# A change to a kernel

A Trainium2 kernel in raw Bass. Each change is traced through the code before it is run; then its result is given, and at the end why.

## The inputs

From the reference program:

~~~python
D_MODEL = 1024
BATCH = 1
SEQ = 512
DEPTH = 2
D_FF = 2816
DN_ALPHA = (2.0 * DEPTH) ** 0.25
DN_BETA = (8.0 * DEPTH) ** -0.25
LN_EPS = 1e-5
N_MOD = 9
RG_WIDTH = D_MODEL
RG_BLOCKS = 16
RG_BLOCK = RG_WIDTH // RG_BLOCKS
CONV_W = 4
RG_C = 8.0
GLA_HEADS = 4
GLA_DK = (D_MODEL // 2) // GLA_HEADS
GLA_DV = D_MODEL // GLA_HEADS
GLA_RANK = 16
GLA_TAU = 16.0
GLA_CHUNK = 64
EVEN_SPLITS = (RG_WIDTH, RG_WIDTH, GLA_HEADS * GLA_DK, GLA_HEADS * GLA_DK,
               GLA_HEADS * GLA_DV, GLA_HEADS * GLA_DV, GLA_RANK)
EVEN_OFFSETS = tuple(int(o) for o in np.cumsum(EVEN_SPLITS)[:-1])
EVEN_IN = sum(EVEN_SPLITS)
EVEN_MIX = RG_WIDTH + GLA_HEADS * GLA_DV
MLA_HEADS = 8
MLA_NOPE = 128
MLA_ROPE = 64
MLA_V = 128
MLA_Q_RANK = 256
MLA_KV_RANK = 128
MLA_QBLOCK = 128
ROPE_THETA = 10000.0
ODD_IN = MLA_Q_RANK + MLA_KV_RANK + MLA_ROPE
N_EVEN = (DEPTH + 1) // 2
N_ODD = DEPTH // 2
F32 = jnp.float32
GRID_W = 64
CTX_LEN = 256
HEAD_DIM = 64
D_CONV = 512
CONV_K = 31
def setup_inputs(seed=0):
    out = dict(first_inputs(seed))
    for name, value in second_inputs(seed + 1).items():
        if name != "x":
            out[name + "_2"] = value
    return out
def setup_inputs(seed=0):
    import zlib
    import numpy as np
    out = dict(_drawn_inputs(seed))
    spreads = {}
    factors = {'mod_b': 5.251,
     'conv_b': 7.623,
     'rg_ba': 8.0,
     'rg_bx': 8.0,
     'gla_wa2': 3.562,
     'gla_ba': 8.0,
     'gla_norm_g': 8.0,
     'q_norm_g': 8.0,
     'kv_norm_g': 8.0,
     'ctx_2': 4.102,
     'norm_g_2': 8.0,
     'b_ada_2': 5.991,
     'conv_b_2': 8.0,
     'cln_g_2': 8.0,
     'cln_b_2': 8.0,
     'na_q_norm_2': 8.0,
     'na_k_norm_2': 8.0,
     'na_rpb_2': 8.0,
     'wa_q_norm_2': 8.0,
     'wa_k_norm_2': 8.0,
     'wa_sink_2': 8.0}
    for name, (base, spread) in spreads.items():
        noise = np.random.default_rng([zlib.crc32(name.encode()), seed]).standard_normal(out[name].shape)
        drawn = base * np.exp(spread * noise) if base else spread * noise
        out[name] = jnp.asarray(drawn.astype(out[name].dtype))
    for name, factor in factors.items():
        out[name] = (out[name] * factor).astype(out[name].dtype)
    return out
~~~

## The kernel

This version passes the check below. Parts that the changes do not touch are left out, as marked.

~~~python
from contextlib import ExitStack
import numpy as np
import concourse.bass as bass
from concourse import mybir
F32 = mybir.dt.float32
F32R = mybir.dt.float32r
I32 = mybir.dt.int32
ALU = mybir.AluOpType
ACT = mybir.ActivationFunctionType
D = 1024
S = 512
NT = 8
LN_EPS = 1e-5
EPS = 1e-6
ALPHA = 4.0 ** 0.25
# ... lines 16 to 22 stand in the diff
    ("conv2_w", 248), ("conv2_b", 8), ("cln_g", 8), ("cln_b", 8), ("na_q", 2), ("na_k", 2), ("wa_q", 2),
    ("wa_k", 2), ("sink", 16), ("freq", 1),
]
CONST = [("ones", 128), ("bones", 128), ("rax", 128), ("ident", 128), ("rmla", 128), ("cmask", 512),
# ... lines 27 to 34 left out
CONST_AT, NCONST = places(CONST)
class Lin:
    def __init__(self, name, tensor, idx, mgs, kt, k0, mt, kch, split, low, toks):
        self.name, self.tensor, self.idx, self.mgs, self.kt, self.k0 = name, tensor, idx, list(mgs), kt, k0
# ... lines 39 to 42 left out
    def first(self, m):
        return self.slab0 + (m // self.mt) * len(self.cuts)
    def ahead(self, m):
        last, n = self.first(m) + len(self.cuts) - 1, self.first(m)
# ... lines 47 to 66 left out
        self.slot, self.before = None, None
# ... lines 68 to 98 left out
    for k0 in (0, 4):
# ... lines 100 to 204 left out
        assert key not in self.at, key
# ... lines 206 to 224 left out
def _build(nc, a, out, ctx):
    te, ve, se, ge, sy = nc.tensor, nc.vector, nc.scalar, nc.gpsimd, nc.sync
    ev = Events(nc, ctx)
    at, newest = ev.at, ev.newest
    def sig(*key):
        return ev.count_up(1, key)
    def dsig(*key):
        return ev.count_up(16, key)
    def prev(engine):
        return newest[engine]
    def close(engine, phase):
        at[(engine + "_end", phase)] = newest[engine]
    def sb(name, n, dt=F32):
        return ctx.enter_context(nc.sbuf_tensor(name, [128, n], dt))
    cols = sb("cols", NCOL)
    const = sb("const", NCONST)
    modc = sb("modc", 144)
# ... lines 242 to 248 stand in the diff
        base = o0 // 8 * 8
        key = (base, o1, dt == F32R)
        if key not in cuts:
            i = len(cuts)
            with ExitStack() as inner:
                if base:
                    inner.enter_context(nc.sbuf_tensor(f"before{i}", [128, base], F32))
                cuts[key] = inner.enter_context(nc.sbuf_tensor(f"cut{i}", [128, o1 - base], dt))
        return cuts[key][:, o0 - base:o1 - base]
    def ar(o0, o1):
        return cut(o0, o1, F32)
    def rr(o0, o1):
        return cut(o0, o1, F32R)
    PS = [ctx.enter_context(nc.psum_tensor(f"ps{i}", [128, 512], F32)) for i in range(8)]
    def col(name, i=0, n=1):
        return cols[:, COL_AT[name][0] + i:COL_AT[name][0] + i + n]
    def con(name, i=0, n=None):
        o, w = CONST_AT[name]
        return const[:, o + i:o + i + (w if n is None else n)]
    def region(off, nt, n):
        return ar(off, off + nt * n).rearrange("p (t n) -> p t n", n=n)
# ... lines 270 to 273 left out
    def epsc(v):
        return small[:, 0:1] if v == LN_EPS else small[:, 1:2]
    ones, ident, one_col = con("ones"), con("ident"), small[:, 2:3]
# ... lines 277 to 284 left out
    first = [ar(F0 + 2 * D * t, F0 + 2 * D * (t + 1)) for t in range(8)]
# ... lines 286 to 298 left out
    QT, KT, VT, LR = region(F0, 4, 512), region(F0 + 2048, 4, 512), region(F0 + 4096, 4, 1024), region(F0 + 8192, 4, 512)
# ... lines 300 to 307 left out
    CQ = region(F0, 4, 512)
    QN = region(F0 + 2048, NT, 512)
    QP = region(F0 + 6144, 4, 512)
    KN = region(F0 + 8192, NT, 512)
    VM = region(F0 + 12288, 4, 1024)
    posb = ar(F0 + 16384, F0 + 16896).bitcast(I32)
    UT = [ar(23040 + 512 * i, 23040 + 512 * (i + 1)) for i in range(16)]
# ... lines 315 to 322 left out
    AG = region(P0 + 4 * CPW, 4, 768)
    Y = region(P0, NT, 768)
    P1 = P0 + 6324
    NQ, NK, NV = region(P1, 4, 768), region(P1 + 3072, 4, 768), region(P1 + 6144, 6, 512)
# ... lines 327 to 341 stand in the diff
        return UH[:, k, g[0]:g[1]], UL[:, k, g[0]:g[1]]
# ... lines 343 to 380 left out
    def sp_linear(name):
        L = LIN[name]
# ... lines 383 to 412 left out
        for _ in range(n):
# ... lines 414 to 436 left out
    bank_until, turn, bank, kept = [None] * 8, [0], {}, set()
    def pe_take(until):
        while turn[0] % 8 in kept:
            turn[0] += 1
        b = turn[0] % 8
        turn[0] += 1
        if bank_until[b] is not None:
            te.wait_ge(*(yield bank_until[b]))
        bank_until[b] = until
        return b
    def pe_weights(n):
        te.wait_ge(*(yield low_of(n) if SLABS[n].lin.split else raw_of(n)))
    def pe_linear(name, x, groups, until, ready, after=None, beside=None):
        L = LIN[name]
# ... lines 451 to 477 left out
    def pe_linear_tok(name, x, until, ready, ncol=256, c0s=(0,)):
# ... lines 479 to 520 left out
    def nothing(m):
        return
        yield
    def pe_sum(parts, lhs, n, until, key):
        b = bank[key] = yield from pe_take(until)
        for i, (t, ready) in enumerate(parts):
# ... lines 527 to 544 left out
        for i, (v, key) in enumerate(((cb, "d_cb"), (cb2, "d_c2"), (cc, "d_cc"))):
# ... lines 546 to 561 left out
        se.activation(e, e, ACT.Exp, scale=-1.0).then_inc(*sig("a_lam", 1))
# ... lines 563 to 606 left out
        ve.scalar_tensor_tensor(out=q, in0=p, scalar=2.0, in1=q, op0=ALU.mult, op1=ALU.add).then_inc(*sig("v_lam", 7))
# ... lines 608 to 621 left out
        name, tile0, _ = [x for x in ffn_parts(l, f, half) if x[1] <= tile][-1]
# ... lines 623 to 809 left out
    def dve_ln(tag, h, m, last=4):
# ... lines 811 to 876 left out
        for k0 in (0, 4):
# ... lines 878 to 991 left out
        for k0 in (0, 4):
# ... lines 993 to 1023 left out
        for k0 in (0, 4):
# ... lines 1025 to 1171 left out
            ve.tensor_tensor_scan(bc, con("cmask"), LR[:, h, :], 0.0, ALU.mult, ALU.add).then_inc(*sig("v_bc", h))
# ... lines 1173 to 1245 left out
    def pe_rope(i, x, ready, n, r):
        b = bank["p_rp", i] = yield from pe_take(("v_rp0", i))
        te.wait_ge(*(yield ready))
# ... lines 1249 to 1260 left out
    def mla_jobs():
        out = []
        for h in range(8):
            r = slice(64 * (h % 2), 64 * (h % 2) + 64)
# ... lines 1265 to 1272 stand in the diff
        for name in ab("oi"):
            after = (lambda m: pe_ln(u, "B") if m == 0 else nothing(m)) if name[-1] == "A" else None
# ... lines 1275 to 1288 left out
    def act_odd():
# ... lines 1290 to 1305 left out
        for i in range(2):
            se.wait_ge(*(yield "p_cs", i))
            se.activation(TA[2 + i], PS[bank["p_cs", i]][:, :], ACT.Sqrt, bias=epsc(LN_EPS),
                          scale=D / (256, 128)[i]).then_inc(*sig("a_cstd", i))
# ... lines 1310 to 1370 left out
    def pool_odd():
# ... lines 1372 to 1374 left out
        for t in range(NT):
            ge.wait_ge(*(yield "a_oh", t))
            ge.tensor_tensor(UL[:, t, :], QN[:, t, :], UH[:, t, :].bitcast(F32), ALU.subtract).then_inc(*sig("g_ol", t))
        yield from pool_tail(("oo",), "o", (1, 2))
    def sp_odd():
        for name in ab("oi"):
            yield from sp_linear(name)
        sy.wait_ge(*(yield "v_x", "f10", 0))
# ... lines 1383 to 1418 stand in the diff
        for i in range(n + 3):
# ... lines 1420 to 1488 stand in the diff
    def act_ctx():
# ... lines 1490 to 1522 left out
    def act_mod(l, key, src, n, off, o):
# ... lines 1524 to 1527 left out
        for t in range(NT):
            se.wait_ge(*(yield "v_rn", key, t))
            se.activation(NH[:, t, off:off + n], t512[o + t % 2][:, 0:n], ACT.Identity, bias=adac[:, i + 24 * l + t:i + 24 * l + t + 1],
                          scale=ca[:, t:t + 1]).then_inc(*sig("a_nh", key, t))
# ... lines 1532 to 1536 left out
        ve.scalar_tensor_tensor(out=ca, in0=ad[:, 8:16], scalar=1.0, in1=col("norm_g", 8 * l, 8), op0=ALU.add,
                                op1=ALU.mult).then_inc(*sig("v_ca", key))
# ... lines 1539 to 1561 left out
    def nready(l, both):
        def ready(k, gi):
# ... lines 1564 to 1569 left out
    def pe_head_sums(key, groups, o):
        for gi, g in enumerate(groups):
            n = g[1] - g[0]
# ... lines 1573 to 1595 stand in the diff
            for gi, g in enumerate(groups):
                n = g[1] - g[0]
# ... lines 1598 to 1604 stand in the diff
                ve.wait_ge(*(yield "p_hb", key, t, gi))
                xt = x[:, t, g[0]:g[1]]
                ve.scalar_tensor_tensor(out=xt, in0=xt, scalar=gcol, in1=PS[bank["p_hb", key, t, gi]][:, 0:g[1] - g[0]],
# ... lines 1608 to 1611 left out
    def act_wk_norm(l, gi):
        n0, n1 = GR[gi]
        se.wait_ge(*(yield "p_hb", ("wq", l), 3, 0))
# ... lines 1615 to 1618 left out
        se.activation(t512[0][:, 0:n1 - n0], WK[:, 0, n0:n1], ACT.Square).then_inc(*sig("a_wsq", l, gi))
        se.wait_ge(*(yield "p_ws", l, gi))
        se.activation(t512[1][:, 0:n1 - n0], PS[bank["p_ws", l, gi]][:, 0:n1 - n0], ACT.Sqrt, bias=epsc(EPS),
                      scale=1.0 / 64).then_inc(*sig("a_wstd", l, gi))
# ... lines 1623 to 1628 left out
        ve.scalar_tensor_tensor(out=WK[:, 0, n0:n1], in0=WK[:, 0, n0:n1], scalar=gq[:, 3:4], in1=r, op0=ALU.mult,
                                op1=ALU.mult).then_inc(*sig("v_wn", l, gi))
# ... lines 1631 to 1640 left out
    def dve_taps(l, n, tiles_made=4):
        plan = taps_of(l)
        for _ in range(n):
            if taps_done[l] >= len(plan) or plan[taps_done[l]][0] >= tiles_made:
                return
            t, c0, w, h0, j0 = plan[taps_done[l]]
            taps_done[l] += 1
            o = AG[:, t, h0:h0 + w]
            for j in range(j0, min(j0 + 4, 31)):
                x, c = CP[:, t, c0 + j:c0 + j + w], col("conv2_w", 124 * l + 4 * j + t)
                if j == 0:
                    ve.wait_ge(*(yield "v_cp", l, t, 0))
                    ve.tensor_scalar(o, x, c, col("conv2_b", 4 * l + t), ALU.mult, ALU.add).then_inc(*sig("v_tap", l, t, h0, j))
                else:
                    ve.wait_ge(*prev("v"))
                    ve.scalar_tensor_tensor(out=o, in0=x, scalar=c, in1=o, op0=ALU.mult, op1=ALU.add).then_inc(*sig("v_tap", l, t, h0, j))
# ... lines 1657 to 1703 left out
    def dve_conv_norm(l):
        for c0, n, h0, g in spans(l):
# ... lines 1706 to 1710 left out
            ve.reciprocal(t512[2][:, 0:n], t512[2][:, 0:n]).then_inc(*sig("v_cr", l, h0))
            ve.wait_ge(*prev("v"))
            for t in range(4):
# ... lines 1714 to 1716 left out
                ve.tensor_tensor(o, o, t512[2][:, 0:n], ALU.mult).then_inc(*sig("v_cn2", l, h0, t))
    def act_branch(l, tag, groups, close_to):
        def epilogue(m):
            for gi, g in enumerate(groups):
# ... lines 1721 to 1725 left out
                se.activation(t512[i][:, 0:n], PS[bank[(tag, l), m, gi]][:, 0:n], ACT.Silu).then_inc(*sig("a_gate", tag, l, m, gi))
                se.wait_ge(*(yield "v_bp", tag, l, m, gi))
# ... lines 1728 to 1733 stand in the diff
                ve.wait_ge(*(yield "a_gate", tag, l, m, gi))
                tb = t512[i][:, 0:n]
# ... lines 1736 to 1761 left out
    def dve_merge(l, i, ms, groups):
        for m in ms:
# ... lines 1764 to 1775 left out
            yield from dve_linear(("merge", l, i, m), nothing)
            yield from dve_linear(("proj", l, i, m), epilogue)
    def pool_merge(l, i, ms):
# ... lines 1779 to 1818 stand in the diff
            yield from pe_rms(key, 512 if key[0] == "x" else 256, 0 if key[0] == "x" else 5)
# ... lines 1820 to 1825 left out
# ... lines 1826 to 1848 stand in the diff
        yield from pe_wk_norm(l, 1)
        yield from pe_merge(l, 1, [3], QG, ready)
        for t in range(4):
            yield from pe_rope((l, t), WQ[:, t, 0:512], ("v_hn", ("wq", l), t, 0), 512, con("rax"))
            yield from pe_merge(l, 1, [4 + t], QG, ready)
# ... lines 1854 to 1860 stand in the diff
        yield from pe_linear(("wo", l), nrhs, QG, lambda m, gi: ("v_out", l, m, gi), lambda k, gi: [(("v_yl", "g_yl2")[k % 2], l, k)])
    def act_second(l):
        QG, full = groups_of(l), l == 0
        nq = QG[-1][1]
        for key in sums_of(l):
            x = key[0] == "x"
            if l == 0:
                ready = lambda t: ("v_x", "f11", "B", t)
            else:
                ready = lambda t: ("v_out", 0, t, 0 if x else 1)
# ... lines 1871 to 1873 left out
        def glu(m):
            if m % 2:
                t = m // 2
                se.wait_ge(*(yield "p_mm", ("glu", l), m))
                for gi, (c0, n, h0, g) in enumerate(spans(l)):
                    if t >= 2:
                        se.wait_ge(*(yield "v_cp", l, t - 2, gi))
                    se.activation(t512[2 * gi + t % 2][:, 0:n], PS[bank[("glu", l), m, gi]][:, 0:n], ACT.Sigmoid).then_inc(*sig("a_glu", l, t, gi))
        def to(dst, name, kind, groups, fn=ACT.Copy):
# ... lines 1883 to 1888 left out
        def tok(name, dst, ncol, d0, kind):
            yield from act_slabs(LIN[name].ahead(0))
            for t in range(6):
                se.wait_ge(*(yield "p_mm", name, t, 0))
                se.activation(dst[:, t, d0:d0 + ncol], PS[bank[name, t, 0]][:, 0:ncol], ACT.Copy).then_inc(*sig(*kind, t))
# ... lines 1894 to 1896 left out
        yield from act_linear(("nk", l), to(NK, ("nk", l), "a_nk", GR))
        se.wait_ge(*(yield "v_cp", l, 3, len(QG) - 1))
# ... lines 1899 to 1907 stand in the diff
            se.wait_ge(*(yield "v_b0", l, t))
            se.activation(BH[:, t, 0:nq], BF[t % 2][:, 0:nq], ACT.Copy).then_inc(*sig("a_bh0", l, t))
# ... lines 1910 to 1913 left out
        yield from act_linear(("wq", l), to(WQ, ("wq", l), "a_wq", QG))
# ... lines 1915 to 1921 stand in the diff
        yield from act_wk_norm(l, 0)
# ... lines 1923 to 1929 stand in the diff
        se.wait_ge(*(yield "p_end", ("merged", l)))
        for m in range(NT):
            se.wait_ge(*(yield "v_y", l, 2, m, len(QG) - 1))
            se.activation(NH[:, m, 0:nq], Y[:, m, 0:nq], ACT.Copy).then_inc(*sig("a_yh2", l, m))
        yield from act_linear(("wo", l), nothing)
    def dve_second(l):
        QG, full = groups_of(l), l == 0
# ... lines 1937 to 1939 left out
        for i, nme in enumerate(("na_q", "na_k", "wa_q", "wa_k")):
            ve.tensor_scalar(gq[:, i:i + 1], col(nme, l), 0.125 if i % 2 == 0 else 1.0, None, ALU.mult).then_inc(*sig("v_gq", l, i))
# ... lines 1942 to 1965 left out
        yield from dve_linear(("nk", l), taps(3))
# ... lines 1967 to 1978 stand in the diff
# ... lines 1979 to 1992 left out
# ... lines 1993 to 1999 stand in the diff
# ... lines 2000 to 2004 left out
        for t in range(4):
            yield from dve_rope((l, t), WQ[:, t, 0:512], 512, con("cosx"), con("sinx"), t512[2], t512[3])
# ... lines 2007 to 2013 stand in the diff
# ... lines 2014 to 2024 left out
        QG = groups_of(l)
# ... lines 2026 to 2046 left out
    def sp_second(l):
        for name in (("glu", l), ("nq", l), ("nk", l), ("nv", l, 0), ("nv", l, 1)):
# ... lines 2049 to 2058 stand in the diff
            yield from sp_linear(("proj", l, 0, m))
        for name in (("ngate", l), ("wq", l), ("wk", l), ("wv", l)):
# ... lines 2061 to 2154 left out
def _consts():
# ... lines 2156 to 2180 left out
    out["sinx"][:] = np.sin(ang)
# ... lines 2182 to 2191 stand in the diff
    j = np.arange(64)[:, None]
# ... lines 2193 to 2234 left out
    kv = g["w_kv_up"][0].reshape(128, 8, 256)
# ... lines 2236 to 2281 left out
    build(nc, aps, out)
# ... lines 2283 to 2289 stand in the diff
    out = nc.dram_tensor("out_x", (D, S), F32, kind="ExternalOutput").ap()
# ... lines 2291 to 2294 left out
~~~

## The check

Each version is built for the chip and then run in the instruction-level simulator with its race detector on. The run must end, and the outputs must be finite and agree with the reference within bounds. A version can fail by a data race, a semaphore race, a deadlock, NaN or inf, wrong values, a read of memory that it has not written, or a refusal by the build. The simulator fills memory that was never written with NaN and refuses most reads of bytes that still belong to an earlier tile.

## Change 1, to the kernel above

~~~diff
--- before.py
+++ after.py
@@ -16,7 +16,7 @@
 NEG = -1e30
 NRAW = 3
 MRING = 3
-ARENA = 49000
+ARENA = 52800
 COLS = [
     ("mod_b", 144), ("ln_g", 48), ("ln_b", 48), ("conv_w", 32), ("conv_b", 8), ("rg_ba", 8), ("rg_bx", 8),
     ("rg_lam", 8), ("gla_ba", 4), ("gla_g", 2), ("q_g", 2), ("kv_g", 1), ("norm_g", 16), ("b_ada", 48),
@@ -242,7 +242,7 @@
     adac = sb("adac", 96)
     deriv = sb("deriv", 144)
     small = sb("small", 4)
-    st = sb("st", 16)
+    st = sb("st", 32)
     cuts = {}
     def cut(o0, o1, dt):
         assert o1 <= ARENA, (o0, o1)
@@ -327,15 +327,16 @@
     BH, BL = rregion(P1 + 3072, 4, 768)
     SG = region(P1 + 6144, 4, 768)
     Z0 = P1 + 9216
-    WQ, WK, WV = region(P1, 4, 768), region(Z0 + 4096, 1, 768), region(Z0 + 4864, 6, 128)
-    SBUFS = [ar(Z0 + 768 * i, Z0 + 768 * (i + 1)) for i in range(3)]
-    PBUFS = [ar(Z0 + 768 * i, Z0 + 768 * (i + 1)) for i in range(3, 5)]
-    tt_sb = ar(Z0 + 3840, Z0 + 5632)
-    assert Z0 + 5632 <= ARENA
-    t512 = [ar(Z0 + 512 * i, Z0 + 512 * (i + 1)) for i in range(11)]
+    SBUFS = [region(Z0 + 1536 * i, 2, 768) for i in range(3)]
+    PBUFS = [region(Z0 + 1536 * i, 2, 768) for i in range(3, 5)]
+    Z1 = Z0 + 7680
+    tt_sb = [ar(Z1, Z1 + 1792), ar(13312, 13312 + 1792)]
+    assert Z1 + 1792 <= ARENA
+    WQ, WK, WV = region(P1, 4, 768), region(Z1, 1, 768), region(Z1 + 768, 6, 128)
+    t512 = [ar(Z0 + 512 * i, Z0 + 512 * (i + 1)) for i in range(15)]
     BF = [ar(Z0 + 768 * i, Z0 + 768 * (i + 1)) for i in range(2)]
-    sel = [const[:, CONST_AT["rmla"][0] + 8 * t:CONST_AT["rmla"][0] + 8 * t + 8] for t in range(4)]
-    back = [const[0:8, CONST_AT["cmask"][0] + 128 * t:CONST_AT["cmask"][0] + 128 * t + 128] for t in range(4)]
+    sel = const[:, CONST_AT["rmla"][0]:CONST_AT["rmla"][0] + 32]
+    back = [const[32 * t:32 * t + 32, CONST_AT["cmask"][0]:CONST_AT["cmask"][0] + 128] for t in range(4)]
     gq = deriv[:, 96:100]
     GR = [(0, 512), (512, 768)]
     def urhs(k, g):
@@ -1265,8 +1266,8 @@
             for qb in range(4):
                 w, q = (qb + 1) * 128, slice(qb * 128, qb * 128 + 128)
                 out.append(dict(
-                    init=-3e38, scale=192.0 ** -0.5, sink=None, bufs=(UT[8:12], UT[12:14]), rows=(0, 128), out=QN[:, h, q],
-                    scores=[(w, [(QN[:, h, q], KN[:, h, 0:w]), (QP[r, h // 2, q], CQ[r, 3, 0:w])], con("causal", 512 - w, w), None)],
+                    scale=192.0 ** -0.5, bufs=(UT[8:12], UT[12:14]), out=QN[:, h, q],
+                    scores=(w, [(QN[:, h, q], KN[:, h, 0:w]), (QP[r, h // 2, q], CQ[r, 3, 0:w])], con("causal", 512 - w, w)),
                     v=[VM[:, k, h * 128:(h + 1) * 128] for k in range(qb + 1)]))
         return out
     def pe_odd(u):
@@ -1383,36 +1384,30 @@
         sy.dma_start(posb, a["positions"].to_broadcast([128, S])).then_inc(*dsig("d_pos"))
         for name in [("qn",), ("qp",), ("kn",), ("vu",)] + ab("oo"):
             yield from sp_linear(name)
-    def chunks(J):
-        n = sum(w for w, _, _, _ in J["scores"]) // 128
-        return [(b0, min(n, b0 + 4)) for b0 in range(0, n, 4)]
     def pe_attention(tag, jobs):
         n = len(jobs)
         for i in range(n + 3):
             if i < n:
-                for gi, (w, pairs, _, _) in enumerate(jobs[i]["scores"]):
-                    b = bank["p_s", tag, i, gi] = yield from pe_take(("v_max", tag, i, gi))
-                    for k, (lh, rh) in enumerate(pairs):
-                        ins = te.matmul(PS[b][:, 0:w], lh, rh, start=k == 0, stop=k == len(pairs) - 1)
-                    ins.then_inc(*sig("p_s", tag, i, gi))
+                w, pairs, _ = jobs[i]["scores"]
+                b = bank["p_s", tag, i] = yield from pe_take(("v_max", tag, i))
+                for k, (lh, rh) in enumerate(pairs):
+                    ins = te.matmul(PS[b][:, 0:w], lh, rh, start=k == 0, stop=k == len(pairs) - 1)
+                ins.then_inc(*sig("p_s", tag, i))
             if 0 <= i - 2 < n:
                 J = jobs[i - 2]
                 sbuf = J["bufs"][0][(i - 2) % len(J["bufs"][0])]
                 te.wait_ge(*(yield "v_p", tag, i - 2))
-                for ci, (b0, b1) in enumerate(chunks(J)):
-                    b = bank["p_t", tag, i - 2, ci] = yield from pe_take((("a_pt", "v_pt")[ci], tag, i - 2))
-                    for k in range(b0, b1):
-                        ins = te.transpose(PS[b][:, (k - b0) * 128:(k - b0 + 1) * 128], sbuf[:, k * 128:(k + 1) * 128], ident)
-                    ins.then_inc(*sig("p_t", tag, i - 2, ci))
+                b = bank["p_t", tag, i - 2] = yield from pe_take(("a_pt", tag, i - 2))
+                for k in range(J["scores"][0] // 128):
+                    ins = te.transpose(PS[b][:, k * 128:(k + 1) * 128], sbuf[:, k * 128:(k + 1) * 128], ident)
+                ins.then_inc(*sig("p_t", tag, i - 2))
             if 0 <= i - 3 < n:
                 J = jobs[i - 3]
                 pbuf = J["bufs"][1][(i - 3) % len(J["bufs"][1])]
                 b = bank["p_pv", tag, i - 3] = yield from pe_take(("a_av", tag, i - 3))
-                for ci in range(len(chunks(J))):
-                    te.wait_ge(*(yield ("a_pt", "v_pt")[ci], tag, i - 3))
-                p0, p1 = J["rows"]
+                te.wait_ge(*(yield "a_pt", tag, i - 3))
                 for k, vk in enumerate(J["v"]):
-                    ins = te.matmul(PS[b][p0:p1, 0:128], vk, pbuf[:, k * 128:(k + 1) * 128], start=k == 0, stop=k == len(J["v"]) - 1)
+                    ins = te.matmul(PS[b][:, 0:128], vk, pbuf[:, k * 128:(k + 1) * 128], start=k == 0, stop=k == len(J["v"]) - 1)
                 ins.then_inc(*sig("p_pv", tag, i - 3))
     def act_attention(tag, jobs):
         n = len(jobs)
@@ -1420,69 +1415,152 @@
             if i < n:
                 J = jobs[i]
                 sbuf = J["bufs"][0][i % len(J["bufs"][0])]
-                at_, nm, sm, es = sum(x[0] for x in J["scores"]), *[st[:, 4 * (i % 4) + k:4 * (i % 4) + k + 1] for k in (1, 2, 3)]
+                w, nm, sm = J["scores"][0], *[st[:, 4 * (i % 4) + k:4 * (i % 4) + k + 1] for k in (1, 2)]
                 se.wait_ge(*(yield "v_nmax", tag, i))
-                se.activation(sbuf[:, 0:at_], sbuf[:, 0:at_], ACT.Exp, bias=nm, accum_out=sm).then_inc(*sig("a_exp", tag, i))
-                if J["sink"] is not None:
-                    se.activation(es, J["sink"], ACT.Exp, bias=nm).then_inc(*sig("a_sink", tag, i))
+                se.activation(sbuf[:, 0:w], sbuf[:, 0:w], ACT.Exp, bias=nm, accum_out=sm).then_inc(*sig("a_exp", tag, i))
             if 0 <= i - 2 < n:
                 J = jobs[i - 2]
-                pbuf = J["bufs"][1][(i - 2) % len(J["bufs"][1])]
-                b0, b1 = chunks(J)[0]
-                se.wait_ge(*(yield "p_t", tag, i - 2, 0))
+                pbuf, w = J["bufs"][1][(i - 2) % len(J["bufs"][1])], J["scores"][0]
+                se.wait_ge(*(yield "p_t", tag, i - 2))
                 if i - 2 >= len(J["bufs"][1]):
                     se.wait_ge(*(yield "p_pv", tag, i - 2 - len(J["bufs"][1])))
-                se.activation(pbuf[:, 0:b1 * 128], PS[bank["p_t", tag, i - 2, 0]][:, 0:b1 * 128], ACT.Copy).then_inc(*sig("a_pt", tag, i - 2))
+                se.activation(pbuf[:, 0:w], PS[bank["p_t", tag, i - 2]][:, 0:w], ACT.Copy).then_inc(*sig("a_pt", tag, i - 2))
             if 0 <= i - 3 < n:
-                J = jobs[i - 3]
-                p0, p1 = J["rows"]
                 se.wait_ge(*(yield "p_pv", tag, i - 3))
-                se.activation(J["out"], PS[bank["p_pv", tag, i - 3]][p0:p1, 0:128], ACT.Copy).then_inc(*sig("a_av", tag, i - 3))
-    def dve_attention(tag, jobs, between=lambda i: nothing(i)):
+                se.activation(jobs[i - 3]["out"], PS[bank["p_pv", tag, i - 3]][:, 0:128], ACT.Copy).then_inc(*sig("a_av", tag, i - 3))
+    def dve_attention(tag, jobs):
         n = len(jobs)
-        for i in range(n + 3):
+        for i in range(n + 2):
             if i < n:
                 J = jobs[i]
                 ns = len(J["bufs"][0])
                 sbuf = J["bufs"][0][i % ns]
                 mx, nm = [st[:, 4 * (i % 4) + k:4 * (i % 4) + k + 1] for k in (0, 1)]
                 if i >= ns:
-                    ve.wait_ge(*(yield "p_t", tag, i - ns, len(chunks(jobs[i - ns])) - 1))
-                first_, o = J["init"], 0
-                for gi, (w, _, mask, ready) in enumerate(J["scores"]):
-                    ve.wait_ge(*(yield "p_s", tag, i, gi))
-                    if ready is not None:
-                        ve.wait_ge(*(yield ready))
-                    if gi:
-                        ve.wait_ge(*prev("v"))
-                    ve.tensor_tensor_reduce(sbuf[:, o:o + w], PS[bank["p_s", tag, i, gi]][:, 0:w], mask, J["scale"], first_,
-                                            ALU.add, ALU.max, mx).then_inc(*sig("v_max", tag, i, gi))
-                    first_, o = mx, o + w
+                    ve.wait_ge(*(yield "p_t", tag, i - ns))
+                w, _, mask = J["scores"]
+                ve.wait_ge(*(yield "p_s", tag, i))
+                ve.tensor_tensor_reduce(sbuf[:, 0:w], PS[bank["p_s", tag, i]][:, 0:w], mask, J["scale"], -3e38,
+                                        ALU.add, ALU.max, mx).then_inc(*sig("v_max", tag, i))
                 ve.wait_ge(*prev("v"))
                 if i >= 4:
-                    ve.wait_ge(*(yield "a_exp" if jobs[i - 4]["sink"] is None else "a_sink", tag, i - 4))
+                    ve.wait_ge(*(yield "a_exp", tag, i - 4))
                 ve.tensor_scalar(nm, mx, -1.0, None, ALU.mult).then_inc(*sig("v_nmax", tag, i))
             if 0 <= i - 1 < n:
                 J = jobs[i - 1]
-                sbuf = J["bufs"][0][(i - 1) % len(J["bufs"][0])]
-                o, sm, es = sum(x[0] for x in J["scores"]), *[st[:, 4 * ((i - 1) % 4) + k:4 * ((i - 1) % 4) + k + 1] for k in (2, 3)]
-                if J["sink"] is not None:
-                    ve.wait_ge(*(yield "a_sink", tag, i - 1))
-                    ve.tensor_tensor(sm, sm, es, ALU.add).then_inc(*sig("v_sum", tag, i - 1))
+                sbuf, w = J["bufs"][0][(i - 1) % len(J["bufs"][0])], J["scores"][0]
+                sm = st[:, 4 * ((i - 1) % 4) + 2:4 * ((i - 1) % 4) + 3]
+                ve.wait_ge(*(yield "a_exp", tag, i - 1))
+                ve.reciprocal(sm, sm).then_inc(*sig("v_rsum", tag, i - 1))
+                ve.wait_ge(*prev("v"))
+                ve.tensor_scalar(sbuf[:, 0:w], sbuf[:, 0:w], sm, None, ALU.mult).then_inc(*sig("v_p", tag, i - 1))
+    def stat(i, k, s=None):
+        o = 8 * (i % 4) + 2 * k
+        return st[:, o:o + 2] if s is None else st[:, o + s:o + s + 1]
+    def pe_pairs(tag, jobs):
+        n = len(jobs)
+        for i in range(n + 3):
+            if i < n:
+                J, w = jobs[i], jobs[i]["w"]
+                for s in range(2 if w else 0):
+                    b = bank["p_s", tag, i, s] = yield from pe_take(("v_max", tag, i, s))
+                    te.matmul(PS[b][:, 0:w], J["q"][s], J["k"][s], start=True, stop=True).then_inc(*sig("p_s", tag, i, s))
+                for s in range(2):
+                    b = bank["p_sx", tag, i, s] = yield from pe_take(("v_max", tag, i, 2 + s))
+                    te.matmul(PS[b][:, 0:256], J["q"][s], J["kx"][s], start=True, stop=True).then_inc(*sig("p_sx", tag, i, s))
+            if 0 <= i - 2 < n:
+                w, sbuf = jobs[i - 2]["w"], SBUFS[(i - 2) % 3]
+                for s in range(2 if w else 0):
+                    te.wait_ge(*(yield "a_exp", tag, i - 2, s))
+                    b = bank["p_t", tag, i - 2, s] = yield from pe_take(("a_pt", tag, i - 2, s))
+                    for k in range(0, w, 128):
+                        ins = te.transpose(PS[b][:, k:k + 128], sbuf[:, s, k:k + 128], ident)
+                    ins.then_inc(*sig("p_t", tag, i - 2, s))
+                b = bank["p_tx", tag, i - 2] = yield from pe_take(("v_pt", tag, i - 2))
+                for s in range(2):
+                    te.wait_ge(*(yield "a_exp", tag, i - 2, s))
+                    for k in range(0, 256, 128):
+                        ins = te.transpose(PS[b][:, 256 * s + k:256 * s + k + 128], sbuf[:, s, w + k:w + k + 128], ident)
+                ins.then_inc(*sig("p_tx", tag, i - 2))
+            if 0 <= i - 3 < n:
+                J, w, pbuf = jobs[i - 3], jobs[i - 3]["w"], PBUFS[(i - 3) % 2]
+                b = bank["p_pv", tag, i - 3] = yield from pe_take(("v_o", tag, i - 3))
+                te.wait_ge(*(yield "v_rsum", tag, i - 3))
+                for s in range(2):
+                    te.matmul(PS[b][64 * s:64 * s + 64, 128:256], stat(i - 3, 2, s).to_broadcast([128, 64]), ident, start=True, stop=True)
+                for s in range(2 if w else 0):
+                    te.wait_ge(*(yield "a_pt", tag, i - 3, s))
+                te.wait_ge(*(yield "v_pt", tag, i - 3))
+                nv = len(J["v"][0])
+                for k in range(nv):
+                    for s in range(2):
+                        ins = te.matmul(PS[b][64 * s:64 * s + 64, 0:128], J["v"][s][k], pbuf[:, s, k * 128:(k + 1) * 128],
+                                        start=k == 0, stop=k == nv - 1)
+                ins.then_inc(*sig("p_pv", tag, i - 3))
+    def act_pairs(tag, jobs):
+        n = len(jobs)
+        for i in range(n + 3):
+            if i < n:
+                J, sbuf = jobs[i], SBUFS[i % 3]
+                se.wait_ge(*(yield "v_nmax", tag, i))
+                for s in range(2):
+                    x = sbuf[:, s, 0:J["w"] + 256]
+                    se.activation(x, x, ACT.Exp, bias=stat(i, 1, s), accum_out=stat(i, 2, s)).then_inc(*sig("a_exp", tag, i, s))
+                for s in range(2 if J["sink"] else 0):
+                    se.activation(stat(i, 3, s), J["sink"][s], ACT.Exp, bias=stat(i, 1, s)).then_inc(*sig("a_sink", tag, i, s))
+            if 0 <= i - 2 < n:
+                w, pbuf = jobs[i - 2]["w"], PBUFS[(i - 2) % 2]
+                for s in range(2 if w else 0):
+                    se.wait_ge(*(yield "p_t", tag, i - 2, s))
+                    if i >= 4:
+                        se.wait_ge(*(yield "p_pv", tag, i - 4))
+                    se.activation(pbuf[:, s, 0:w], PS[bank["p_t", tag, i - 2, s]][:, 0:w], ACT.Copy).then_inc(*sig("a_pt", tag, i - 2, s))
+            if 0 <= i - 3 < n:
+                se.wait_ge(*(yield "p_pv", tag, i - 3))
+                se.activation(jobs[i - 3]["out"], PS[bank["p_pv", tag, i - 3]][:, 0:128], ACT.Copy).then_inc(*sig("a_av", tag, i - 3))
+    def dve_pairs(tag, jobs, between=lambda i: nothing(i)):
+        n = len(jobs)
+        for i in range(n + 3):
+            if i < n:
+                J, w, sbuf = jobs[i], jobs[i]["w"], SBUFS[i % 3]
+                if i >= 3:
+                    ve.wait_ge(*(yield "p_tx", tag, i - 3))
+                for s in range(2 if w else 0):
+                    ve.wait_ge(*(yield "p_s", tag, i, s))
+                    if J["table"]:
+                        ve.wait_ge(*(yield J["table"][s]))
+                    ve.tensor_tensor_reduce(sbuf[:, s, 0:w], PS[bank["p_s", tag, i, s]][:, 0:w], J["mask"][s], 1.0, J["first"][s],
+                                            ALU.add, ALU.max, stat(i, 0, s)).then_inc(*sig("v_max", tag, i, s))
+                for s in range(2):
+                    ve.wait_ge(*(yield "p_sx", tag, i, s))
+                    if w:
+                        ve.wait_ge(*(yield "v_max", tag, i, s))
+                    ve.tensor_tensor_reduce(sbuf[:, s, w:w + 256], PS[bank["p_sx", tag, i, s]][:, 0:256], con("causal", 0, 256),
+                                            1.0, stat(i, 0, s) if w else J["first"][s], ALU.add, ALU.max,
+                                            stat(i, 0, s)).then_inc(*sig("v_max", tag, i, 2 + s))
+                ve.wait_ge(*prev("v"))
+                if i >= 4:
+                    ve.wait_ge(*((yield "a_sink", tag, i - 4, 1) if jobs[i - 4]["sink"] else (yield "a_exp", tag, i - 4, 1)))
+                ve.tensor_scalar(stat(i, 1), stat(i, 0), -1.0, None, ALU.mult).then_inc(*sig("v_nmax", tag, i))
+            if 0 <= i - 1 < n:
+                sm = stat(i - 1, 2)
+                if jobs[i - 1]["sink"]:
+                    ve.wait_ge(*(yield "a_sink", tag, i - 1, 1))
+                    ve.tensor_tensor(sm, sm, stat(i - 1, 3), ALU.add).then_inc(*sig("v_sum", tag, i - 1))
                     ve.wait_ge(*prev("v"))
                 else:
-                    ve.wait_ge(*(yield "a_exp", tag, i - 1))
+                    ve.wait_ge(*(yield "a_exp", tag, i - 1, 1))
                 ve.reciprocal(sm, sm).then_inc(*sig("v_rsum", tag, i - 1))
-                ve.wait_ge(*prev("v"))
-                ve.tensor_scalar(sbuf[:, 0:o], sbuf[:, 0:o], sm, None, ALU.mult).then_inc(*sig("v_p", tag, i - 1))
-            if 0 <= i - 2 < n and len(chunks(jobs[i - 2])) > 1:
-                J = jobs[i - 2]
-                pbuf = J["bufs"][1][(i - 2) % len(J["bufs"][1])]
-                b0, b1 = chunks(J)[1]
-                ve.wait_ge(*(yield "p_t", tag, i - 2, 1))
-                if i - 2 >= len(J["bufs"][1]):
-                    ve.wait_ge(*(yield "p_pv", tag, i - 2 - len(J["bufs"][1])))
-                ve.tensor_copy(pbuf[:, b0 * 128:b1 * 128], PS[bank["p_t", tag, i - 2, 1]][:, 0:(b1 - b0) * 128]).then_inc(*sig("v_pt", tag, i - 2))
+            if 0 <= i - 2 < n:
+                w, pbuf = jobs[i - 2]["w"], PBUFS[(i - 2) % 2]
+                ve.wait_ge(*(yield "p_tx", tag, i - 2))
+                if i >= 4:
+                    ve.wait_ge(*(yield "p_pv", tag, i - 4))
+                ve.tensor_copy(pbuf[:, :, w:w + 256], PS[bank["p_tx", tag, i - 2]][:, :].rearrange("p (a n) -> p a n", a=2)).then_inc(*sig("v_pt", tag, i - 2))
+            if 0 <= i - 3 < n:
+                o = jobs[i - 3]["out"]
+                ve.wait_ge(*(yield "a_av", tag, i - 3))
+                ve.tensor_tensor(o, o, PS[bank["p_pv", tag, i - 3]][:, 128:256], ALU.mult).then_inc(*sig("v_o", tag, i - 3))
             yield from between(i)
     def pe_ctx():
         yield from pe_rms(("cx", 0), 256, 5)
@@ -1573,23 +1651,21 @@
             b = bank["p_hs", key, gi] = yield from pe_take(("a_hstd", key, gi))
             for t in range(4):
                 te.wait_ge(*(yield "a_hsq", key, gi, t))
-                te.matmul(PS[b][0:8, 0:n], sel[t], t512[o + t % 2][:, 0:n], start=t == 0, stop=t == 3).then_inc(*sig("p_hs", key, gi, t))
+                te.matmul(PS[b][32 * t:32 * t + 32, 0:n], sel, t512[o + t][:, 0:n], start=True, stop=True).then_inc(*sig("p_hs", key, gi, t))
     def act_head_sums(key, x, groups, o):
         for gi, g in enumerate(groups):
             n = g[1] - g[0]
             for t in range(4):
-                if t >= 2:
-                    se.wait_ge(*(yield "p_hs", key, gi, t - 2))
-                elif gi:
-                    se.wait_ge(*(yield "p_hs", key, gi - 1, 3))
-                se.activation(t512[o + t % 2][:, 0:n], x[:, t, g[0]:g[1]], ACT.Square).then_inc(*sig("a_hsq", key, gi, t))
+                if gi:
+                    se.wait_ge(*(yield "p_hs", key, gi - 1, t))
+                se.activation(t512[o + t][:, 0:n], x[:, t, g[0]:g[1]], ACT.Square).then_inc(*sig("a_hsq", key, gi, t))
             se.wait_ge(*(yield "p_hs", key, gi, 3))
-            se.activation(t512[o + 2 + gi][0:8, 0:n], PS[bank["p_hs", key, gi]][0:8, 0:n], ACT.Sqrt, bias=epsc(EPS)[0:8],
+            se.activation(t512[o + 4 + gi][:, 0:n], PS[bank["p_hs", key, gi]][:, 0:n], ACT.Sqrt, bias=epsc(EPS),
                           scale=1.0 / 64).then_inc(*sig("a_hstd", key, gi))
     def dve_head_sums(key, groups, o):
         for gi, g in enumerate(groups):
             ve.wait_ge(*(yield "a_hstd", key, gi))
-            r = t512[o + 2 + gi][0:8, 0:g[1] - g[0]]
+            r = t512[o + 4 + gi][:, 0:g[1] - g[0]]
             ve.reciprocal(r, r).then_inc(*sig("v_hr", key, gi))
     def pe_head_scale(key, groups, o):
         for t in range(4):
@@ -1598,7 +1674,7 @@
                 b = bank["p_hb", key, t, gi] = yield from pe_take(("v_hn", key, t, gi))
                 if t == 0:
                     te.wait_ge(*(yield "v_hr", key, gi))
-                te.matmul(PS[b][:, 0:n], back[t], t512[o + 2 + gi][0:8, 0:n], start=True, stop=True).then_inc(*sig("p_hb", key, t, gi))
+                te.matmul(PS[b][:, 0:n], back[t], t512[o + 4 + gi][32 * t:32 * t + 32, 0:n], start=True, stop=True).then_inc(*sig("p_hb", key, t, gi))
     def dve_head_scale(key, x, groups, gcol):
         for t in range(4):
             for gi, g in enumerate(groups):
@@ -1728,6 +1804,7 @@
                 se.activation(BH[:, m, g[0]:g[1]], t512[i][:, 0:n], ACT.Copy).then_inc(*sig("a_bh", tag, l, m, gi))
         yield from act_linear((tag, l), epilogue)
     def dve_branch(l, tag, src, groups):
+        ve.wait_ge(*prev("v"))
         def epilogue(m):
             for gi, g in enumerate(groups):
                 n, i = g[1] - g[0], 2 * gi + m % 2
@@ -1779,40 +1856,37 @@
         for m in ms:
             yield from pool_linear(("merge", l, i, m), nothing)
             yield from pool_linear(("proj", l, i, m), nothing)
-    def ctx_scores(q, k):
-        return (256, [(q, k)], con("causal", 0, 256), None)
+    HEADS = (slice(0, 64), slice(64, 128))
+    def table_at(l, t):
+        return tt_sb[t % 2 if l else 0]
     def na_jobs(l):
         out = []
-        for h in range(8):
-            r = slice(64 * (h % 2), 64 * (h % 2) + 64)
-            vh = [NV[:, k, h * 64:(h + 1) * 64] for k in range(6)]
-            kc = NK[r, h // 2, 512:768]
+        for t in range(4):
+            vh = [[NV[:, k, (2 * t + s) * 64:(2 * t + s + 1) * 64] for k in range(6)] for s in range(2)]
             for qb in range(6 if l == 0 else 4):
-                q = NQ[r, h // 2, qb * 128:(qb + 1) * 128]
-                a0 = 896 * (h % 2) + (6 - 2 * qb) * 64
-                window = [(512, [(q, NK[r, h // 2, 0:512])], tt_sb[:, a0:a0 + 512], (f"d_tt{h % 2}", l, h))]
-                out.append(dict(init=-3e38, scale=1.0, sink=None, bufs=(SBUFS, PBUFS), rows=(r.start, r.stop), out=q,
-                                scores=(window if qb < 4 else []) + [ctx_scores(q, kc)], v=vh if qb < 4 else vh[4:6]))
+                q = slice(qb * 128, (qb + 1) * 128)
+                a0 = (6 - 2 * qb) * 64
+                out.append(dict(w=512 if qb < 4 else 0, q=[NQ[r, t, q] for r in HEADS], k=[NK[r, t, 0:512] for r in HEADS],
+                                kx=[NK[r, t, 512:768] for r in HEADS], first=(-3e38, -3e38), sink=None,
+                                mask=[table_at(l, t)[:, 896 * s + a0:896 * s + a0 + 512] for s in range(2)] if qb < 4 else None,
+                                table=[(f"d_tt{s}", l, t) for s in range(2)] if qb == 0 else None,
+                                v=vh if qb < 4 else [x[4:6] for x in vh], out=NQ[:, t, q]))
         return out
     def wa_jobs(l):
         out = []
-        for i in range(8):
-            h, kv = (i // 2) + 4 * (i % 2), i % 2
-            r = slice(64 * kv, 64 * kv + 64)
-            sk, kc = col("sink", 8 * l + h), WK[r, 0, 512:768]
-            vh = [WV[:, k, kv * 64:(kv + 1) * 64] for k in range(6)]
+        for t in range(4):
+            sk = [col("sink", 8 * l + t + 4 * s) for s in range(2)]
+            vh = [[WV[:, k, s * 64:(s + 1) * 64] for k in range(6)] for s in range(2)]
             for qb in range(6 if l == 0 else 4):
-                q = WQ[r, i // 2, qb * 128:(qb + 1) * 128]
-                k0, k1 = max(0, qb - 1), min(4, qb + 2)
-                m0, w = 128 * (k0 - qb + 1), (k1 - k0) * 128
-                window = [(w, [(q, WK[r, 0, k0 * 128:k1 * 128])], con("wmask", m0, w), None)] if qb < 4 else []
-                out.append(dict(init=sk, scale=1.0, sink=sk, bufs=(SBUFS, PBUFS), rows=(r.start, r.stop), out=q,
-                                scores=window + [ctx_scores(q, kc)], v=(vh[k0:k1] if qb < 4 else []) + vh[4:6]))
+                q = slice(qb * 128, (qb + 1) * 128)
+                k0, k1 = (max(0, qb - 1), min(4, qb + 2)) if qb < 4 else (0, 0)
+                w, m0 = (k1 - k0) * 128, 128 * (k0 - qb + 1)
+                out.append(dict(w=w, q=[WQ[r, t, q] for r in HEADS], k=[WK[r, 0, k0 * 128:k1 * 128] for r in HEADS],
+                                kx=[WK[r, 0, 512:768] for r in HEADS], first=sk, sink=sk, mask=[con("wmask", m0, w)] * 2 if w else None,
+                                table=None, v=[x[k0:k1] + x[4:6] for x in vh], out=WQ[:, t, q]))
         return out
     def groups_of(l):
         return GR if l == 0 else GR[:1]
-    def nax(l):
-        return (6 if l == 0 else 4) * 8 - 1
     def pe_second(l):
         QG, full = groups_of(l), l == 0
         for key in sums_of(l):
@@ -1826,23 +1900,23 @@
         yield from pe_head_sums(("nq", l), QG, 0)
         yield from pe_linear_tok(("nv", l, 0), nlhs, lambda t, c0: ("a_nv", l, 0, t), none)
         yield from pe_head_scale(("nq", l), QG, 0)
-        yield from pe_head_sums(("nk", l), GR, 4)
+        yield from pe_head_sums(("nk", l), GR, 6)
         yield from pe_linear_tok(("nv", l, 1), nlhs, lambda t, c0: ("a_nv", l, 1, t), none)
-        yield from pe_head_scale(("nk", l), GR, 4)
+        yield from pe_head_scale(("nk", l), GR, 6)
         te.wait_ge(*(yield "v_hn", ("nk", l), 3, 1))
         te.wait_ge(*(yield "a_nv", l, 1, 5))
-        yield from pe_attention(("na", l), na_jobs(l))
+        yield from pe_pairs(("na", l), na_jobs(l))
         yield from pe_linear(("agate", l), nrhs, QG, lambda m, gi: ("a_ag", l, m, gi), none)
         yield from pe_conv_norm(l)
         yield from pe_merge(l, 0, range(NT), QG, lambda k, gi: [(("v_bl0", "g_bl0")[k % 2], l, k)])
         yield from pe_linear(("ngate", l), nrhs, QG, lambda m, gi: ("a_gate", "ngate", l, m, gi), none)
         yield from pe_linear(("wq", l), nrhs, QG, lambda m, gi: ("a_wq", l, m, gi), none)
         yield from pe_linear(("wk", l), nrhs, GR, lambda m, gi: ("a_wk", l, gi), none)
-        yield from pe_head_sums(("wq", l), QG, 0)
+        yield from pe_head_sums(("wq", l), QG, 8)
         yield from pe_linear_tok(("wv", l), nlhs, lambda t, c0: ("a_wv", l, t), none, 128)
         ready = lambda k, gi: [("g_bl", "ngate", l, k, gi)]
         yield from pe_merge(l, 1, [0], QG, ready)
-        yield from pe_head_scale(("wq", l), QG, 0)
+        yield from pe_head_scale(("wq", l), QG, 8)
         yield from pe_merge(l, 1, [1], QG, ready)
         yield from pe_wk_norm(l, 0)
         yield from pe_merge(l, 1, [2], QG, ready)
@@ -1854,7 +1928,7 @@
         yield from pe_rope((l, 4), WK[:, 0, 0:512], ("v_wn", l, 0), 512, con("rax"))
         te.wait_ge(*(yield "v_rp", (l, 4)))
         te.wait_ge(*(yield "a_wv", l, 5))
-        yield from pe_attention(("wa", l), wa_jobs(l))
+        yield from pe_pairs(("wa", l), wa_jobs(l))
         yield from pe_linear(("wgate", l), nrhs, QG, lambda m, gi: ("a_gate", "wgate", l, m, gi), none)
         yield from pe_merge(l, 2, range(NT), QG, lambda k, gi: [("g_bl", "wgate", l, k, gi)])
         close("p", ("merged", l))
@@ -1899,9 +1973,9 @@
         se.wait_ge(*prev("a"))
         yield from act_head_sums(("nq", l), NQ, QG, 0)
         yield from tok(("nv", l, 0), NV, 256, 0, ("a_nv", l, 0))
-        yield from act_head_sums(("nk", l), NK, GR, 4)
+        yield from act_head_sums(("nk", l), NK, GR, 6)
         yield from tok(("nv", l, 1), NV, 256, 256, ("a_nv", l, 1))
-        yield from act_attention(("na", l), na_jobs(l))
+        yield from act_pairs(("na", l), na_jobs(l))
         yield from act_linear(("agate", l), to(SG, ("agate", l), "a_ag", QG, ACT.Silu))
         yield from act_conv_norm(l)
         for t in range(4):
@@ -1915,7 +1989,7 @@
         yield from act_linear(("wk", l), to(WK, ("wk", l), "a_wk", GR))
         se.wait_ge(*(yield "g_bl", "ngate", l, 3, len(QG) - 1))
         se.wait_ge(*prev("a"))
-        yield from act_head_sums(("wq", l), WQ, QG, 0)
+        yield from act_head_sums(("wq", l), WQ, QG, 8)
         yield from tok(("wv", l), WV, 128, 0, ("a_wv", l))
         yield from act_merge(l, 1, [0], QG)
         yield from act_merge(l, 1, [1], QG)
@@ -1923,7 +1997,7 @@
         yield from act_merge(l, 1, [2], QG)
         yield from act_wk_norm(l, 1)
         yield from act_merge(l, 1, range(3, 8), QG)
-        yield from act_attention(("wa", l), wa_jobs(l))
+        yield from act_pairs(("wa", l), wa_jobs(l))
         se.wait_ge(*(yield "p_mm", ("proj", l, 1, 7), 0))
         yield from act_branch(l, "wgate", QG, None)
         yield from act_merge(l, 2, range(NT), QG)
@@ -1967,12 +2041,12 @@
         yield from dve_head_sums(("nq", l), QG, 0)
         yield from tok(("nv", l, 0))
         yield from dve_head_scale(("nq", l), NQ, QG, gq[:, 0:1])
-        yield from dve_head_sums(("nk", l), GR, 4)
+        yield from dve_head_sums(("nk", l), GR, 6)
         yield from tok(("nv", l, 1))
         yield from dve_head_scale(("nk", l), NK, GR, gq[:, 1:2])
         close("v", ("heads", l))
         ve.wait_ge(*(yield "p_hb", ("nk", l), 3, 1))
-        yield from dve_attention(("na", l), na_jobs(l), lambda i: dve_taps(l, 1))
+        yield from dve_pairs(("na", l), na_jobs(l), lambda i: dve_taps(l, 2))
         yield from dve_taps(l, 99)
         yield from dve_linear(("agate", l), nothing)
         yield from dve_conv_norm(l)
@@ -1993,7 +2067,7 @@
         yield from dve_branch(l, "ngate", NQ, QG)
         yield from dve_linear(("wq", l), nothing)
         yield from dve_linear(("wk", l), nothing)
-        yield from dve_head_sums(("wq", l), QG, 0)
+        yield from dve_head_sums(("wq", l), QG, 8)
         yield from low_slabs("v", ve, LIN["wv", l].ahead(0))
         yield from dve_merge(l, 1, [0], QG)
         yield from dve_head_scale(("wq", l), WQ, QG, gq[:, 2:3])
@@ -2007,7 +2081,7 @@
             yield from dve_merge(l, 1, [4 + t], QG)
         yield from dve_rope((l, 4), WK[:, 0, 0:512], 512, con("cosx"), con("sinx"), t512[2], t512[3])
         ve.wait_ge(*(yield "p_mm", ("proj", l, 1, 7), 0))
-        yield from dve_attention(("wa", l), wa_jobs(l))
+        yield from dve_pairs(("wa", l), wa_jobs(l))
         yield from dve_branch(l, "wgate", WQ, QG)
         yield from dve_merge(l, 2, range(NT), QG)
         for m in range(0, NT, 2):
@@ -2049,10 +2123,12 @@
             yield from sp_linear(name)
         sy.wait_ge(*(yield "v_end", ("heads", l)))
         sy.wait_ge(*(yield "p_hb", ("nk", l), 3, 1))
-        for h in range(8):
-            if h >= 2:
-                sy.wait_ge(*(yield "v_max", ("na", l), (6 if l == 0 else 4) * (h - 2) + 3, 0))
-            sy.dma_start(tt_sb[:, 896 * (h % 2):896 * (h % 2 + 1)], a["rpb"][l, h]).then_inc(*dsig(f"d_tt{h % 2}", l, h))
+        for t in range(4):
+            last, per = t - (2 if l else 1), 4 if l else 6
+            for s in range(2):
+                if last >= 0:
+                    sy.wait_ge(*(yield "v_max", ("na", l), per * last + 3, s))
+                sy.dma_start(table_at(l, t)[:, 896 * s:896 * (s + 1)], a["rpb"][l, 2 * t + s]).then_inc(*dsig(f"d_tt{s}", l, t))
         yield from sp_linear(("agate", l))
         for m in range(NT):
             yield from sp_linear(("merge", l, 0, m))
@@ -2182,10 +2258,9 @@
     return np.concatenate([out[n] for n, _ in CONST], 1)
 def _sel():
     out = np.zeros((128, 640), np.float32)
-    for t in range(4):
-        for i in range(2):
-            out[64 * i:64 * i + 64, 8 * t + 2 * t + i] = 1.0
-            out[2 * t + i, 128 + 128 * t + 64 * i:128 + 128 * t + 64 * i + 64] = 1.0
+    for i in range(2):
+        out[64 * i:64 * i + 64, i] = 1.0
+        out[i::32, 128 + 64 * i:128 + 64 * i + 64] = 1.0
     return out
 def _rpb(r):
     L = r.shape[0]
@@ -2283,7 +2358,7 @@
 def kernel(**inputs):
     import concourse.bacc as _bacc
     from concourse.bass_utils import run_bass_kernel_spmd as _run
-    nc = _bacc.Bacc("TRN2", target_bir_lowering=False, num_devices=1)
+    nc = _bacc.Bacc("TRN2", target_bir_lowering=False, num_devices=1, dynamic_dma_scratch_size=1024)
     arrays = {f"in_{k}": np.ascontiguousarray(v) for k, v in layout(inputs).items()}
     aps = {k[3:]: nc.dram_tensor(k, v.shape, mybir.dt.from_np(v.dtype), kind="ExternalInput").ap()
            for k, v in arrays.items()}
~~~

### Trace

1. Hunks in order.
- `ARENA` 49000 to 52800; `st` 16 to 32 columns.
- New `SBUFS`/`PBUFS` of 2x768, `Z1`, two `tt_sb` tables, `WK`/`WV` at `Z1`, 15 `t512`, new `sel`/`back`.
- MLA jobs and `*_attention` lose sinks and second chunks.
- New `pe_pairs`, `act_pairs`, `dve_pairs`: two heads per job, keys `p_s`, `p_sx`, `p_t`, `p_tx`, `p_pv`, `v_o`, and `stat`.
- Head sums write quadrants of a bank; head scale reads 32-partition slices; `t512` offsets become 0, 6, 8.
- `dve_branch` gains a wait on `prev("v")`.
- `na_jobs`/`wa_jobs` loop over 4 tiles; `nax` goes; calls are renamed; two groups of up to four taps per trip.
- `sp_second` loads tables per `t` and `s`, keys `d_tt{s}`.
- `_sel` changes; DMA scratch is set to 1024.

2. Space. The arena grows by 3800 x 4 = 15200 bytes and `st` by 64, 15264 in all. The Trainium skill (SBUF) gives the scratch as 16 KiB per partition; 1024 leaves 15360 bytes freed. Growth stays under that by 96 bytes, and the earlier version fitted. Inside the arena, `SBUFS` take Z0..Z0+4608, `PBUFS` end at Z0+7680 = Z1, and 15 x 512 = 7680 also ends at Z1. `WK` and `WV` take 1536 of the 1792 from Z1. The sum closes.

3. Head sums. For t = 0..3 the output is `PS[b][32 * t:32 * t + 32, 0:n]`, `start=True`, each in its own quadrant, so no clear reaches another's bits. `sel` columns 0 and 1 hold the half sums, columns 2..31 are zero. Row 32t+i holds head i; the other rows become sqrt(eps), finite after the reciprocal. `out[i::32, 128 + 64 * i:...]` puts ones at rows 32t+i, so `back[t]` with std rows 32t..32t+31 selects the right head. Row start 96 is a legal tile position. Each (t, gi) has its own bank, so row tiles do not share one.

4. Are the squares safe? For gi = 1, ACT waits on `p_hs, gi - 1, t` before rewriting `t512[o + t]`. For `nq` the slots are 0..5, for `nk` 6..11, for `wq` 8..13. DVE waits on `p_hb, nk, 3, 1` before SBUFS[0] overwrites slots 0..2. ACT first writes PBUFS[0] (slots 9..11) after `p_t` of job 0, which PE issues after those head matmuls and which completes in order. The merge scratch lines are left out; nothing is claimed of them.

5. Pair PSUM. Trip 0 takes banks 0..3, trip 1 takes 4..7, trip 2 takes 0..3 behind `v_max` of job 0 and then 4, 5, 6 behind `v_max` of job 1. Trip 3 takes 7, 0, 1, 2 for scores, 3, 4, 5 for transposes and 6 for PV behind `v_pt` of job 0, given no kept bank. DVE makes `v_pt(0)` on its trip 2. A full trip takes eight, so a bank reused belongs to an earlier trip. Trips with w = 0 take fewer and reach further back. On the last trip, i = n+2, PE issues PV of n-1, ACT copies and DVE multiplies it. No cycle appears.

6. PV bank. The broadcast writes columns 128:256 and then `start=k == 0` at columns 0:128 clears bits in the same quadrants. Does that damage the broadcast? The Trainium skill (PSUM) says only bits are cleared, data stays. The two s groups sit in quadrants 0-1 and 2-3. ACT reads columns 0:128, DVE waits on `a_av` before 128:256, and the next taker waits on `v_o`; no two engines meet in the bank. The product takes one PSUM input. The algebra is right: a [128,64] broadcast of 1/sum against `ident` gives 1/sum[n] on every row.

7. `stat` ring, job 4 over job 0. `v_nmax` 4 waits for `a_sink`/`a_exp` of job 0. ACT's accumulator write to slot 0 comes after its trip-3 wait on `p_pv` 0, which follows the PE read of the reciprocal and through `v_rsum` the DVE reads. SBUFS reuse at i = 3 waits on `p_tx` 0, issued after both `p_t`. PBUFS reuse waits on `p_pv` of i-4. All close.

8. Job mapping. Old i = 2t+s gave h = t+4s in `wa`; the new sink column `8 * l + t + 4 * s` agrees. In `na`, head 2t+s uses rpb `2 * t + s`. For qb = 0, a0 = 384 and 384+512 = 896, in bounds. Output tiles NQ[:, t, q] are overwritten only after both heads' scores were made. The in-place `v_o` is followed by the new wait in `dve_branch`.

9. Table bytes. For l = 0 one buffer is used: t = 1 waits on `v_max` of job 3, s, the last window reader. For l = 1, t uses `tt_sb[t % 2]` and t = 2 waits on job 3, the last reader of table 0. The half s matches. Who else owns 13312..15104 in layer 1 is in lines left out.

10. Table semaphores. Loads use `.then_inc(*dsig(f"d_tt{s}", l, t))`, and DVE waits `(f"d_tt{s}", l, t)` before the first job of each t, job 4t in layer 1. With l = 1: t = 0 has last = -2, t = 1 has last = -1, so neither waits. The SP queue issues d_tt0 for t = 0, d_tt1 for t = 0, then d_tt0 for t = 1 and d_tt1 for t = 1 at once. If the count before is B, the first wait asks d_tt0 for B+16, and both loads can add to it together, up to B+32.

11. Does the queue order those increments? The Trainium skill (DMA) says no: each of 16 engines finishes independently, and with two DMAs in flight on one semaphore a wait for the first can be met partly by the second. Old code sent h and h+1 to different names, and h+2 waited on `v_max` of h, which followed the wait for that load. That guard is missing here for t = 1. At t = 2 the guard is `v_max` of table 0, so t = 1's load may also still be in flight; the fault repeats.

12. Is the semaphore shared by name? The body of `count_up` is left out. The parity written into the first key element, while h was already in the key, points to one semaphore per first element; a semaphore per full key would need no parity. The reading is strong but not printed. In layer 0 each load waits for use of the previous one, so the fault is met only in layer 1.

13. Weighing: arithmetic, banks, rings and space close. The overlay at 13312 stays open for want of lines. The one fault followed to the end is the layer-1 pair of table loads on one `d_tt{s}`: the wait for table 0 can be met by increments of table 1. The forecast is a semaphore race, with a pass next if semaphores are made per load.

Verdict before the run: it fails with a semaphore race (chance of passing: 30 in 100).

### Result

The version failed with a semaphore race.

~~~text
SemaphoreRace: DVE (I-33979) waits for semaphore $189 d_tt0 >= 80, which can be met by SP (I-33955) (incremented it to 80) and also by SP (I-33957) (incremented it to 96): on hardware the wait may pass after either.
~~~

## Trying a fix

Steps 10 and 11 found it: DVE I-33979 waits for `d_tt0` >= 80, layer 1's t = 0 table, while SP I-33955 (80) and I-33957 (96) are in flight together. A repair must order t's load after DVE's wait for t - 1.

~~~diff
--- before.py
+++ after.py
@@ -2125,8 +2125,8 @@
         sy.wait_ge(*(yield "p_hb", ("nk", l), 3, 1))
         for t in range(4):
-            last, per = t - (2 if l else 1), 4 if l else 6
+            last, per = t - 1, 4 if l else 6
             for s in range(2):
                 if last >= 0:
-                    sy.wait_ge(*(yield "v_max", ("na", l), per * last + 3, s))
+                    sy.wait_ge(*(yield "v_max", ("na", l), per * last + (0 if l else 3), s))
                 sy.dma_start(table_at(l, t)[:, 896 * s:896 * (s + 1)], a["rpb"][l, 2 * t + s]).then_inc(*dsig(f"d_tt{s}", l, t))
         yield from sp_linear(("agate", l))
~~~

In layer 1 the loads for t = 1, 2, 3 now follow `v_max` of jobs 0, 4, 8, each after DVE's wait for the previous table on that semaphore. Jobs 4 and 8 also come after jobs 3 and 7, the last readers of the bytes overwritten. Layer 0 is unchanged, no semaphore is added, and no awaited job needs a later load. The main risk is a hidden fault, above all the unprinted owner of 13312..15104. Chance of passing: 77 in 100.

The patched version passed the check.

The run confirms that the new order satisfies the check; the patched version was not run on a chip. The patch cures the fault but adds more order than needed. "A repair must order t's load after DVE's wait for t - 1" is false: separate semaphores for the two tables would also do. Given up in layer 1 are the overlap of the first two tables' loads and a start for t = 2 and 3 one job earlier.

## Why change 1 failed

The rule is the Trainium skill's, on its DMA page: engines finish independently, so a second load's increments can fill the first load's count. It reports stale partitions on trn2 from this shape, so a chip could read an incomplete table (not run). Before the change, `h % 2` in the name and the wait on `v_max` of h - 2 protected these loads, since that job had already waited for the earlier load.

The trace in hindsight. The forecast before the first run was right, and by the true cause. Steps 10 and 11 decided it and hold. The unstated base B is 64, from layer 0's four loads per `s`. The repeat claimed at t = 2 also holds: job 3 says nothing of t = 1's load, so the wait for 96 could be met on the way to 112. The patched version waits on job 4 there, which removes that too.

Step 12 rested on the left-out body of `count_up`; the message, with one `d_tt0` reaching both counts, settles it. The owner of 13312..15104 in step 9 stays unread, though the patched version passes with that overlay kept.

To carry over. When a change gives DMA loads a second buffer, check whether two loads can now be in flight on one semaphore. Where a wait is for the earlier load alone, either give each buffer its own semaphore, or order the later load's increments after the wait for the earlier load or after the increments which that wait counted.
